# A change to a kernel

A Trainium2 kernel in raw Bass. Each change is traced through the code before it is run; then its result is given, and at the end why.

## The inputs

From the reference program:

~~~python
D_MODEL = 1024
BATCH = 1
SEQ = 512
DEPTH = 1
POOL_WIDTH = D_MODEL // 2
POOL_WINDOWS = (2, 4, 8, 16)
N_POOL_GROUPS = len(POOL_WINDOWS)
POOL_GROUP = POOL_WIDTH // N_POOL_GROUPS
N_HEADS = 8
HEAD_DIM = 64
ATTN_WIDTH = N_HEADS * HEAD_DIM
MOBA_BLOCK = 256
MOBA_TOPK = 3
Q_CHUNK = 32
D_FF = 4 * D_MODEL
N_BRANCHES = 2
IN_WIDTH = POOL_WIDTH + 3 * ATTN_WIDTH + N_BRANCHES * D_MODEL
EPS = 1e-6
NEG = -1e30
DEPTH_2 = 2
N_MIXERS = 2
N_DIFF_LAYERS = (DEPTH_2 + 1) // 2
N_SWA_LAYERS = DEPTH_2 // 2
DIFF_HEADS = 8
DIFF_HEAD_DIM = D_MODEL // DIFF_HEADS // 2
DIFF_Q_BLOCK = 128
SWA_Q_HEADS = 16
SWA_KV_HEADS = 4
SWA_GROUP = SWA_Q_HEADS // SWA_KV_HEADS
SWA_HEAD_DIM = D_MODEL // SWA_Q_HEADS
WINDOW = 128
SWA_BLOCK = WINDOW
ROPE_DIM = 64
ROPE_THETA = 10000.0
D_FF_2 = 2816
CONV_WIDTH = 3
PLE_DIM = 256
_drawn_inputs = setup_inputs
def setup_inputs(seed=0):
    out = dict(first_inputs(seed))
    for name, value in second_inputs(seed + 1).items():
        if name != "x":
            out[name + "_2"] = value
    return out
def setup_inputs(seed=0):
    import zlib
    import numpy as np
    out = dict(_drawn_inputs(seed))
    spreads = {}
    factors = {'norm_mix_pre': 3.202,
     'b_gate': 25.634,
     'pool_scale': 11.615,
     'norm_mix_post': 11.205,
     'norm_mlp_pre': 17.527,
     'norm_mlp_post': 13.638,
     'ple_norm_2': 52.101,
     'diff_lambda_2': 5.525,
     'diff_subln_2': 9.155,
     'swa_sinks_2': 29.904,
     'ffn_conv_b_2': 14.106,
     'attn_norm_2': 2.691,
     'ffn_norm_2': 5.331}
    for name, (base, spread) in spreads.items():
        noise = np.random.default_rng([zlib.crc32(name.encode()), seed]).standard_normal(out[name].shape)
        drawn = base * np.exp(spread * noise) if base else spread * noise
        out[name] = __import__('jax').numpy.asarray(drawn.astype(out[name].dtype))
    for name, factor in factors.items():
        out[name] = (out[name] * factor).astype(out[name].dtype)
    return out
~~~

## The kernel

This version passes the check below. Parts that the changes do not touch are left out, as marked.

~~~python
from contextlib import ExitStack
import numpy as np
import concourse.bass as bass
from concourse import mybir
F = mybir.dt.float32
R = mybir.dt.float32r
I32 = mybir.dt.int32
ACT = mybir.ActivationFunctionType
ALU = mybir.AluOpType
AX = mybir.AxisListType.X
S = 512
HALF = 256
# ... lines 13 to 38 left out
    def mark(self, key, by=1):
        self.n += by
        self.at[key] = self.n
        return self.sem, by
class Lane:
    def __init__(self, e):
        self.e, self.seen = e, {}
    def wait_ge(self, signal, key):
        value = 0 if isinstance(self.e, Count) else signal.at[key]
        if self.seen.get(signal.name, 0) < value:
            self.seen[signal.name] = value
            self.e.wait_ge(signal.sem, value)
class Count:
    def wait_ge(self, *a, **k):
        return self
# ... lines 54 to 56 left out
class Pool:
    def __init__(self, views):
        self.views, self.free = dict(enumerate(views)), [(i, ()) for i in range(len(views))]
    def get(self):
        assert self.free, "no buffer is free"
        i, events = self.free.pop(0)
        return i, self.views[i], tuple(events)
    def release(self, i, *events):
        self.free.append((i, events))
# ... lines 66 to 72 left out
        self.free = [x for x in self.free if x[0] < first]
        assert len(gone) == len(self.views) - first
        for i, _ in gone:
            del self.views[i]
        return tuple(t for _, ts in gone for t in ts)
# ... lines 78 to 94 left out
class Machine:
    def __init__(self, nc, ctx):
        def sb(name, shape, dt):
            return ctx.enter_context(nc.sbuf_tensor(name, shape, dt))
        self.ra = sb("ra", [128, 32, 2, S], R)
# ... lines 100 to 106 left out
        self.rope = sb("rope", [128, 2, S], F)
        self.ident = sb("ident", [128, 128], F)
        self.ones = sb("ones", [128, 2], F)
        self.vec = sb("vec", [128, NV], F)
        self.sm = sb("sm", [128, 96], F)
        self.gbuf = sb("gbuf", [128, 4, S], F)
        self.cr = sb("cr", [128, S], F)[:, :]
        self.sr = sb("sr", [128, S], F)[:, :]
        self.banks = [ctx.enter_context(nc.psum_tensor(f"b{i}", [128, S], F)) for i in range(8)]
        self.parked = nc.dram_tensor("parked", (2, 128, NC, S), F, kind="Internal").ap()
        self.turned = nc.dram_tensor("turned", (2, 4, 128, S), F, kind="Internal").ap()
# ... lines 118 to 121 left out
    def sig(self, name):
        return self.signals.setdefault(name, Signal(name))
    def hl(self, i):
        return self.ra[:, i, 0, :], self.ra[:, i, 1, :]
# ... lines 126 to 137 left out
def sync_program(e, m, table):
    w = Lane(e)
    for n, (kind, a) in enumerate(table):
        if kind == "load":
            landed, dst, src, before = a
            for t in before:
# ... lines 144 to 152 left out
            w.wait_ge(*copied)
            e.dma_start(dst, src).then_inc(*parked.mark(n, 16))
        elif kind == "store":
            dst, src, scaled, stored = a
            w.wait_ge(*scaled)
            e.dma_start(dst, src).then_inc(*stored.mark(n, 16))
        elif kind == "put_away":
            dst, src, before, away = a
# ... lines 161 to 166 stand in the diff
                w.wait_ge(*t)
            for j in range(4):
                e.dma_start(dst[32 * j:32 * j + 32], src[j]).then_inc(*moved.mark(n, 16))
        elif kind == "stored":
            w.wait_ge(*a)
def gpsimd_program(e, m, table):
    w = Lane(e)
    w_high, w_low, low, els = (m.sig(k) for k in ("w_high", "w_low_p", "low_p", "elem_p"))
    for n, (kind, a) in enumerate(table):
# ... lines 176 to 181 left out
        elif kind == "split":
# ... lines 183 to 185 left out
            e.tensor_tensor(wl, src, wh.bitcast(F), ALU.subtract).then_inc(*w_low.mark(n))
        elif kind == "rest" and a[4] == "p":
            dl, dh, src, rounded = a[:4]
            w.wait_ge(*rounded)
            e.tensor_tensor(dl, src, dh.bitcast(F), ALU.subtract).then_inc(*low.mark(n))
        elif kind == "sum_square" and a[3] == "p":
            q, squared, sum_ready, _, total = a
# ... lines 193 to 195 left out
        elif kind == "rope" and a[6] == "p":
            sh, t1, sr = a[0], a[1], a[5]
            w.wait_ge(m.sig("rope_v"), (n, 0))
            w.wait_ge(*a[9])
            e.tensor_tensor(sh, sh, sr, ALU.mult).then_inc(*els.mark((n, 0)))
            w.wait_ge(m.sig("rope_v"), (n, 1))
            w.wait_ge(els, (n, 0))
            e.tensor_tensor(t1, t1, sh, ALU.add).then_inc(*els.mark(n))
        elif kind == "silu":
            z, y, conv = a
            w.wait_ge(m.sig("act"), n)
            e.tensor_tensor(y, y, z, ALU.mult).then_inc(*els.mark(n))
        elif kind == "normalize" and a[2] == "p":
            p, su, _, inverse = a
            w.wait_ge(*inverse)
            e.tensor_scalar(p, p, su, 1.0, ALU.mult, ALU.mult).then_inc(*els.mark(n))
def scalar_program(e, m, table):
    w = Lane(e)
    w_high, high, square, act, soft = (m.sig(k) for k in ("w_high", "high", "square", "act", "soft_a"))
    for n, (kind, a) in enumerate(table):
# ... lines 216 to 299 left out
        elif kind == "lambda":
            z, landed = a
            w.wait_ge(m.sig("stat_v"), (n, 1))
# ... lines 303 to 319 left out
def tensor_program(e, m, table):
    w = Lane(e)
    mm, score, turned, pv, stat, w_high = (m.sig(k) for k in ("mm", "score", "turned", "pv", "stat_t", "w_high"))
    for n, (kind, a) in enumerate(table):
# ... lines 324 to 349 left out
        elif kind == "score":
            b, nk, c0, (qh, ql), row, (kh, kl), i, lo, free, high, ready, _ = a
            for t in free + high:
                w.wait_ge(*t)
            ps = m.banks[b][:, c0:c0 + nk]
            rr, qs, ks = slice(row, row + 64), slice(128 * i, 128 * i + 128), slice(lo, lo + nk)
            e.matmul(ps, qh[rr, qs], kh[rr, ks], start=True, stop=False)
            for t in ready:
# ... lines 358 to 363 stand in the diff
                w.wait_ge(*t)
            for q in range(blocks):
                x = e.transpose(m.banks[b][:, 128 * q:128 * q + 128], src[:, 128 * q:128 * q + 128], m.ident[:, :])
            x.then_inc(*turned.mark(n))
        elif kind == "pv":
            (vh, vl), pt, parts, b, high, ready = a[:6]
            for t in high:
                w.wait_ge(*t)
            for k, (kt, lo, hi) in enumerate(parts):
                e.matmul(m.banks[b][:, lo:hi], vh[:, 128 * kt:128 * kt + 128], pt[0][:, kt, lo:hi], start=k == 0,
                         stop=False, skip_group_check=True)
            for t in ready:
                w.wait_ge(*t)
            for k, (kt, lo, hi) in enumerate(parts):
                vs, dst = slice(128 * kt, 128 * kt + 128), m.banks[b][:, lo:hi]
                e.matmul(dst, vl[:, vs], pt[0][:, kt, lo:hi], start=False, stop=False, skip_group_check=True)
                x = e.matmul(dst, vh[:, vs], pt[1][:, kt, lo:hi], start=False, stop=k == len(parts) - 1,
                             skip_group_check=True)
            x.then_inc(*pv.mark(n))
        elif kind == "pv_moved":
            (vh, vl), pt, b, high, ready = a
# ... lines 385 to 389 left out
            for t in ready:
# ... lines 391 to 394 left out
            x.then_inc(*pv.mark(n))
        elif kind == "pv_halves":
            v, pt, parts, b, high, ready, begins, ends = a
            for t in high:
                w.wait_ge(*t)
            for k, (kt, lo, hi) in enumerate(parts):
                e.matmul(m.banks[b][:, lo:hi], v[:, 256 * kt:256 * kt + 128], pt[0][:, kt, lo:hi],
                         start=begins and k == 0, stop=False, skip_group_check=True)
            for t in ready:
                w.wait_ge(*t)
            for k, (kt, lo, hi) in enumerate(parts):
                x = e.matmul(m.banks[b][:, lo:hi], v[:, 256 * kt:256 * kt + 128], pt[1][:, kt, lo:hi], start=False,
                             stop=ends and k == len(parts) - 1, skip_group_check=True)
            x.then_inc(*pv.mark(n))
# ... lines 409 to 429 left out
        elif kind == "pool_mm":
# ... lines 431 to 433 left out
            ps = m.banks[b][:, :]
            e.matmul(ps, pwh[:, cs], gh, start=True, stop=False)
            e.matmul(ps, pwh[:, cs], gl, start=False, stop=False)
            e.matmul(ps, pwl[:, cs], gh, start=False, stop=True).then_inc(*mm.mark((n, 0)))
def vector_program(e, m, table):
    w = Lane(e)
    evac, low, soft, els, stat, rope = (m.sig(k) for k in ("evac", "low_v", "soft_v", "elem_v", "stat_v", "rope_v"))
    banks = m.banks
    for n, (kind, a) in enumerate(table):
# ... lines 443 to 445 left out
        elif kind == "rest" and a[4] == "v":
            dl, dh, src, rounded = a[:4]
            w.wait_ge(*rounded)
            e.tensor_tensor(dl, src, dh.bitcast(F), ALU.subtract).then_inc(*low.mark(n))
        elif kind == "input_low":
# ... lines 451 to 454 left out
            e.scalar_tensor_tensor(out=ul, in0=src, scalar=g, in1=uh.bitcast(F), op0=ALU.mult,
                                   op1=ALU.subtract).then_inc(*low.mark(n))
        elif kind == "sum_square" and a[3] == "v":
            q, squared, sum_ready, _, total = a
# ... lines 459 to 461 left out
        elif kind == "columns":
            D, col, sm_free, eps, ps = a[2], a[3], a[4], a[5], banks[a[6]]
            nb = a[0][0][0].shape[-1] // 128
            x, y, s, u = ps[:, 16:16 + nb], m.sm[:, col:col + nb], ps[:, 32:32 + nb], m.sm[:, col + 4:col + 4 + nb]
            w.wait_ge(m.sig("stat_t"), n)
            for t in sm_free:
                w.wait_ge(*t)
            if eps is None:
                e.tensor_scalar(x, ps[:, 0:nb], 1.0 / D, EPS, ALU.mult, ALU.add).then_inc(*stat.mark((n, 0)))
# ... lines 471 to 496 left out
        elif kind == "angles":
# ... lines 498 to 527 left out
            x.then_inc(*rope.mark(n))
        elif kind == "sine":
            dst, r, reduced, which = a
            if which:
                w.wait_ge(m.sig("act"), n)
                e.tensor_scalar(dst, dst, m.vc("sgn", 0), None, ALU.mult).then_inc(*rope.mark(n))
# ... lines 534 to 579 left out
        elif kind == "add_half":
            ps, other, copied = a
            w.wait_ge(*copied)
            e.tensor_tensor(ps, ps, other, ALU.add).then_inc(*evac.mark(n))
# ... lines 584 to 588 left out
        elif kind in ("turn_low", "out_low"):
            dl, dh, src, rounded = a
            w.wait_ge(*rounded)
            e.tensor_tensor(dl, src, dh.bitcast(F), ALU.subtract).then_inc(*low.mark(n))
# ... lines 593 to 607 left out
        elif kind == "rope":
# ... lines 609 to 612 left out
            e.stream_shuffle(sh, banks[b][:, :], SWAP).then_inc(*rope.mark((n, 0)))
# ... lines 614 to 616 left out
            e.tensor_tensor(t1, banks[b][:, :], cr, ALU.mult).then_inc(*rope.mark((n, 1)))
            if eng == "v":
                w.wait_ge(rope, (n, 0))
                e.tensor_tensor(sh, sh, sr, ALU.mult).then_inc(*rope.mark((n, 2)))
                w.wait_ge(rope, (n, 2))
                e.tensor_tensor(t1, t1, sh, ALU.add).then_inc(*rope.mark(n))
# ... lines 623 to 654 left out
        elif kind == "residual_norm":
            b, y, hk, gain, rb, y_done, free = a
            ps = banks[b][:, :]
# ... lines 658 to 661 left out
            e.tensor_tensor(ps, y, banks[STB][:, :], ALU.mult).then_inc(*els.mark((n, 0)))
# ... lines 663 to 673 left out
        elif kind == "accumulate":
            dst, b, mm_done, before = a
            w.wait_ge(*mm_done)
            w.wait_ge(*before)
            e.tensor_tensor(dst, banks[b][:, :], dst, ALU.add).then_inc(*evac.mark(n))
        elif kind == "lambda":
# ... lines 680 to 687 left out
            w.wait_ge(m.sig("act"), n)
# ... lines 689 to 694 left out
        elif kind == "fold_rope":
# ... lines 696 to 699 left out
            e.tensor_tensor(m.cr, m.rope[:, 0, :], m.rb[:, :], ALU.mult).then_inc(*rope.mark((n, 0)))
            e.tensor_tensor(m.sr, m.rope[:, 1, :], m.rb[:, :], ALU.mult).then_inc(*rope.mark(n))
# ... lines 702 to 714 left out
        elif kind == "conv_two":
# ... lines 716 to 722 left out
            if times is not None:
                gate, gated = times
                w.wait_ge(els, (n, 1))
                w.wait_ge(*gated)
                e.tensor_tensor(y, y, gate, ALU.mult).then_inc(*els.mark(n))
# ... lines 728 to 744 left out
            e.tensor_tensor(hk, hk, banks[b][:, 0:HALF], ALU.mult).then_inc(*els.mark(n))
def piece_time(n):
    return 0.16 + 0.53 * n / S
PSUM_READS = ("scaled_out", "scaled_q", "relu", "gated", "accumulate", "residual", "out_copy", "out_scale", "final",
              "out_low", "pool_scale")
def duration(kind, engine, a):
    if engine == "pe":
        if kind == "mm":
# ... lines 753 to 758 stand in the diff
            return 2.74
        if kind in ("pv", "pv_halves"):
            return sum((3 if kind == "pv" else 2) * max(0.109, 0.0133 + (hi - lo) / 2400.0) for _, lo, hi in a[2])
        if (kind == "columns" and a[0][0][0].shape[-1] == HALF) or (kind == "spread" and a[4] == 2):
            return 0.45
        return 0.9
    if kind in ("scaled_half", "final") or (kind in ("sigmoid", "times", "residual", "square_of", "input_high", "sum_square")
                                            and a[0].shape[-1] == HALF):
        return 0.75 if engine == "gp" else piece_time(HALF)
    if engine == "sp":
        return 2.8 if kind == "put_away" else 5.2
    if kind in ("round", "rest") and a[0].shape[-1] == 2 * S:
        return dict(ac=1.1, ve=1.25, gp=2.7)[engine]
    if engine == "gp":
        return 0.6 if kind == "normalize" else 2.6 if kind == "rope" else 1.35
# ... lines 774 to 779 left out
    if kind in ("row_max", "mask_min", "exp", "normalize", "turn_high", "turn_low", "combine"):
# ... lines 781 to 785 left out
    if kind in ("reciprocal", "sum_ratio", "sink_column", "eps_sums"):
# ... lines 787 to 789 left out
    if kind in ("rope", "residual_norm", "fold_rope", "lambda"):
# ... lines 791 to 796 left out
class Schedule:
    def __init__(self, m, A, out, units):
        self.m, self.plan, self.units, self.rows = m, units, [], []
        self.last = {}
        self.clock = dict(pe=0.0, ve=0.0, ac=0.0, gp=0.0, sp=0.0)
        self.begun, self.ended = [], {}
        build(self, m, A, out)
    def row(self, kind, *args):
        self.rows.append((kind, args))
        self.begun.append(self.time_of(args))
        return len(self.rows) - 1
    def time_of(self, events):
        if isinstance(events, tuple):
            if len(events) == 2 and isinstance(events[0], Signal):
                name, key = events[0].name, events[1]
# ... lines 812 to 816 left out
    def done(self, engine, name, key):
        n = key[0] if isinstance(key, tuple) else key
        kind, args = self.rows[n]
        start = max(self.clock[engine], self.begun[n] + 0.06)
        took = duration(kind, engine, args)
        self.begun[n] = self.ended[(name, key)] = start + took
        self.clock[engine] = start + max(0.06, took - (0.0 if engine in ("pe", "gp") else 2.2 if engine == "sp" else 0.09))
        self.last[engine] = (self.m.sig(name), key)
        return self.last[engine]
    def now(self, engine):
        return (self.last[engine],) if engine in self.last else ()
class Flow:
    def __init__(self, sc):
        self.sc, self.products, self.waiting = sc, None, []
    def add(self, process):
        step = next(process, None)
        if step is not None:
            self.waiting.append((*step, process))
# ... lines 835 to 837 left out
    def run(self, products):
        self.products = products
        sc, more = self.sc, True
        while self.waiting or more:
# ... lines 842 to 846 left out
            now = sc.clock["pe"]
# ... lines 848 to 855 left out
            before = len(self.waiting)
            if more:
                step = next(self.products, "end")
# ... lines 859 to 861 left out
                if step != "idle" or len(self.waiting) != before:
# ... lines 863 to 865 left out
def build(sc, m, A, out):
    h, fa, sm, banks, vec, hl, vc = m.h, m.fa, m.sm, m.banks, m.vec, m.hl, m.vc
    row, done, now, plan = sc.row, sc.done, sc.now, sc.plan
    rope, cr, sr = m.rope, m.cr, m.sr
# ... lines 870 to 874 left out
    bank_free = [()] * 8
# ... lines 876 to 885 left out
    def put_weights(k):
        slot = k % NP
        name, i = plan[k]
        sig = m.sig(f"raw{slot}")
# ... lines 890 to 914 left out
    launch = flow.add
# ... lines 916 to 928 left out
        return sorted(lb, key=lambda b: float("inf") if bank_free[b] is None else sc.time_of(tuple(bank_free[b])))
    def high_of(lows):
        return tuple(sc.rows[n][1][3] if sc.rows[n][0] in ("rest", "input_low", "turn_low", "out_low") else (signal, n)
                     for signal, n in lows)
# ... lines 933 to 940 left out
    def linear(name, G, K, rhs, ntiles, evac, lb, first=0):
        kk = 4 // G
        base = first * K // 4
        for g in range(ntiles // G):
            got = banks_of(lb, G)
            while got is None:
                yield "idle"
                got = banks_of(lb, G)
            bs, freed = got
            for ku in range(K // kk):
                unit = next_unit(name, base + g * (K // kk) + ku)
                for q in range(kk):
                    k = ku * kk + q
                    while rhs(k) is None:
                        yield "idle"
                    places = tuple((b, (q * G + j) * 128) for j, b in enumerate(bs))
                    multiply(unit, places, rhs(k), freed, k == 0, k == K - 1,
                             lambda j, b, t: evac(first + g * G + j, b, t))
                    freed = ()
                    yield
# ... lines 961 to 976 left out
    T = Pool([m.tmp[:, i, :] for i in range(NT)])
# ... lines 978 to 986 left out
        for i, _ in gone:
            del T.views[i]
        return tuple(t for _, ts in gone for t in ts)
    def parts_of(dst, src, made, eng, free, tell, scale=1.0):
        dh, dl = dst
        yield 0, "ac", lambda: (*made, *free())
        hi = done("ac", "high", row("round", dh, src, tuple(made), tuple(free()), scale))
        yield 0, eng, lambda: (hi,)
        n = row("rest", dl, dh, src, hi, eng)
        tell(done("ve", "low_v", n) if eng == "v" else done("gp", "low_p", n))
# ... lines 997 to 1000 left out
        bank_free[bank] = stat["cols"][col] = (done("ve", "stat_v", n),)
# ... lines 1002 to 1004 left out
        bank_free[bank] = None
# ... lines 1006 to 1010 left out
    def square(x, src, made, then=None):
# ... lines 1012 to 1019 left out
        i, q, free = T.get()
# ... lines 1021 to 1027 left out
        eng = "v" if x["left"] == 1 else x["sums"] or ("p" if sc.clock["gp"] + 0.5 < sc.clock["ve"] else "v")
# ... lines 1029 to 1051 left out
        bank_free[STB] = (x["rb"],)
    def scaled(x, b, tok, need=3):
        yield 0, "v", lambda: (tok, x["rb"]) if x["rb"] and len(T.free) >= need else None
        i, z, free = T.get()
        v = done("ve", "evac", row("scaled_out", z, b, x["rb"], free, tok))
        bank_free[b] = stat["rb_use"] = (v,)
# ... lines 1058 to 1060 left out
        sig = m.sig(f"in{nin[0]}")
# ... lines 1062 to 1092 left out
        ps, g = banks[b][:, :], vc(gain[0], gain[1] + k)
# ... lines 1094 to 1100 left out
        bank_free[b] = (x["tok"][k][0], h_tok[k][0])
# ... lines 1102 to 1106 left out
        (i0, ang, f0), (i1, n1, f1), (i2, nh, f2), (i3, r, f3) = (T.get() for _ in range(4))
        v = load(ang.bitcast(I32), A["pos"], *f0)
        before = (*f1, *f2, *f3)
        for step in range(16):
# ... lines 1111 to 1161 left out
    def heads(n, VT, span, O, PTb, P_of, p_done, rank0, per, tbk, last_scored, last_tbk):
# ... lines 1163 to 1178 left out
        def turns_of(t):
            for i in range(4):
# ... lines 1181 to 1187 left out
                lo, hi = span(i)
# ... lines 1189 to 1196 left out
        def products_of(t):
            for g, (blocks, parts) in enumerate(groups):
# ... lines 1199 to 1206 left out
                ready = (*vt, *(small[(t, i)] for i in blocks))
# ... lines 1208 to 1223 left out
    def heads_moved(n, VT, O, PTb, P_of, p_done, rank):
        raised = [m.ra[:, PTb + 2 * z:PTb + 2 * z + 2, :, :].rearrange("p a b c -> p (a b c)") for z in range(2)]
        pt = [x.rearrange("p (i j k a) -> p k i j a", i=4, j=4, k=4) for x in raised]
        flipped, away, moved, low, used = {}, {}, {}, {}, {}
# ... lines 1228 to 1239 left out
        def put_away(t, i):
            yield 0, "sp", lambda: (flipped[(t, i)],)
            before = (flipped[(t, i)], *([moved[(t - 2, i // 2)]] if t > 1 else []))
            away[(t, i)] = done("sp", f"away{i}", row("put_away", m.turned[t % 2, i], fa[:, 4 + i, :], before,
                                                      m.sig(f"away{i}")))
        def move_of(t):
            for half, eng in enumerate("vp"):
                def before():
# ... lines 1248 to 1256 left out
                def tell(y, half=half):
                    low[(t, half)] = y
# ... lines 1259 to 1280 left out
    def attention_pairs(npairs, Q, KT, VT, span, c0, sinks, mask_of, slope, O, PTb, norm_on, steps):
# ... lines 1282 to 1285 left out
        def soft(t, i, b, score):
# ... lines 1287 to 1289 left out
            yield 0, "ve", lambda: (score, *made)
            n = row("mask_min", x["p"][:, 0:wide], banks[b][:, c0(i):c0(i) + wide], mk, slope(t), nm, score,
# ... lines 1292 to 1304 left out
            else:
                yield 0, "gp", lambda: (r,)
                p_done[(t, i)] = done("gp", "elem_p", row("normalize", p, su, norm_on, r))
        def scores(p):
            for step in steps:
                def need():
                    if len(PB.free) < 2 * len(step) or None in (bank_free[sbk[0]], bank_free[sbk[1]]):
# ... lines 1312 to 1315 left out
                yield 8 * p + 2 * step[0], "pe", need
                if sinks and p + step[0] == 0:
                    sinks(0, sbk[0])
                    sinks(1, sbk[1])
                bs = rot(sbk), rot(sbk)
                made = {}
                for i in step:
                    lo, hi = span(i)
                    nk = hi - lo
                    for t, b in zip((2 * p, 2 * p + 1), bs):
                        k, buf, free = PB.get()
                        nm, su = (sm[:, 24 + 4 * k + z:25 + 4 * k + z] for z in range(2))
# ... lines 1328 to 1335 stand in the diff
                        made[t] = done("pe", "score", n)
                for i in step:
                    for t, b in zip((2 * p, 2 * p + 1), bs):
                        launch(soft(t, i, b, made[t]))
            scored.add(p)
            if p + 1 < npairs:
                launch(scores(p + 1))
        def P_of(t, i, freed=None):
            x = tile[(t, i)]
            if freed:
                PB.release(x["k"], freed)
# ... lines 1347 to 1350 left out
    def attention_diff(n, Q, KT, VT, span, O, PTb):
# ... lines 1352 to 1355 left out
        def soft(t, i, bs, score):
# ... lines 1357 to 1359 left out
            yield 0, "ve", lambda: (score[0],)
            for c, b in enumerate(bs):
                nm = sm[:, 24 + 4 * k + c:25 + 4 * k + c]
                v = done("ve", "soft_v", row("row_max", nm, b, score[c], ()))
                parts.append((b, (a, pb)[c], nm, su[c], v, ((*x["free"], *sum1_free.get(t % 2, ())), ())[c]))
# ... lines 1365 to 1368 left out
            sum1_tok[t] = sum1_tok.get(t, ()) + (e,)
# ... lines 1370 to 1375 left out
        def scores(t):
            for i2 in (0, 2):
# ... lines 1378 to 1385 left out
                for i in (i2, i2 + 1):
                    lo, hi = span(i)
                    k, a, free = PB.get()
                    bs, score = [], []
                    for c in range(2):
                        b = rot(wide_sbk)
                        qh, ql, _, qt = Q(t)
                        kh, kl, _, kt_ = KT(t)
# ... lines 1394 to 1397 left out
                        score.append(done("pe", "score", r))
                    tile[(t, i)] = dict(k=k, p=a, free=free,
                                        su=(sum1(t, i), sm[:, 26 + 4 * k:27 + 4 * k]))
                    made.append((t, i, bs, score))
# ... lines 1402 to 1406 left out
        def P_of(t, i, freed=None):
            x = tile[(t, i)]
            if freed:
                PB.release(x["k"], freed)
# ... lines 1411 to 1413 left out
    qk_tok = {}
    always = lambda: True
    def v_tile(x, dst, key, gate, halves=True, tbk=tbk):
        def process(b, tok):
            i, z, v = yield from scaled(x, b, tok, 5)
            yield 0, "pe", lambda: (v, *bank_free[tbk[0]]) if gate() and bank_free[tbk[0]] is not None else None
            tb = rot(tbk)
            t = done("pe", "turned", row("turn", tb, z, 4, bank_free[tb], (v,)))
            T.release(i, t)
            bank_free[tb] = None
            yield 0, "ac", lambda: (t,)
            (vh, vl), src = hl(dst), banks[tb][:, :]
            if halves:
                (vh, vl), src = halves_of(dst), src.rearrange("p (k f) -> p k f", f=64)
            hi = done("ac", "high", row("turn_high", vh, src, t, ()))
            yield 0, "ve", lambda: (hi,)
            lo = done("ve", "low_v", row("turn_low", vl, vh, src, hi))
            bank_free[tb] = qk_tok[key] = (lo,)
        return lambda _, b, tok: launch(process(b, tok))
    t_cr = [None]
    def fold(x, before):
        yield 0, "v", lambda: (x["rb"], *t_rope) if x["rb"] and len(t_rope) == 2 else None
        t_cr[0] = done("ve", "rope_v", row("fold_rope", x["rb"], (*t_rope, *before)))
        stat["rb_use"] = (t_cr[0],)
    def rope_tile(dst, key, scale=1.0, gate=always, free=lambda: now("pe"), eng="p", low="p"):
        def process(b, tok):
            yield 0, "v", lambda: (tok, t_cr[0]) if t_cr[0] and len(T.free) >= 5 else None
            i, sh, f1 = T.get()
            j, t1, f2 = T.get()
            n = row("rope", sh, t1, b, tok, cr, sr, eng, f1, f2, t_cr[0])
            bank_free[b] = (done("ve", "rope_v", (n, 1)),)
            g = done("ve", "rope_v", n) if eng == "v" else done("gp", "elem_p", n)
            T.release(i, g)
            yield 0, "ac", lambda: (g,) if gate() else None
            def tell(y):
                T.release(j, y)
# ... lines 1450 to 1455 stand in the diff
    def halves_of(slot):
        x = m.ra[:, slot, :, :].rearrange("p a b -> p (a b)").rearrange("p (k z f) -> p z k f", z=2, f=64)
        return x[:, 0, :, :], x[:, 1, :, :]
    def O1(t, pv_done):
        j, r = t // 2, 64 * (t % 2)
        oh, ol = (z[r:r + 64, :] for z in hl(OO + j))
        src, other = banks[obk][r:r + 64, :], banks[obk][64 - r:128 - r, :]
        yield 0, "ac", lambda: (pv_done,)
# ... lines 1464 to 1471 left out
        lo = done("ve", "low_v", row("out_low", ol, oh, src, hi))
        bank_free[obk] = (lo,)
        o_tok[j] = o_tok.get(j, ()) + (lo,)
# ... lines 1475 to 1481 left out
    def rhs_a(blk):
        return lambda k: (*hl(a_slot(blk, k)), a_tok[(blk, k)]) if (blk, k) in a_tok else None
    def small_consts():
        yield 0, "v", lambda: () if len(T.free) > 4 else None
        i, z, free = T.get()
        n = row("lambda", z, load(z[:, 0:256], A["lam"], *free))
        done("ac", "act", n)
        T.release(i, done("ve", "stat_v", n))
    pts, parked = {}, {}
    def layer_input(l, k, free):
        yield 0, "ac", lambda: () if len(T.free) > 4 else None
        i, z, f = T.get()
        t_p = load(z, A["p"][l][:, k, :], *f)
        def tell(y):
            T.release(i, y)
            pts[(l, k)] = (y,)
        yield from parts_of(hl(24 + k), z, (t_p,), "v", lambda: free, tell)
    def park(l):
        def f(j, b, tok):
            def process():
                yield 0, "ac", lambda: (tok,) if len(T.free) > 2 else None
                i, z, free = T.get()
                c = done("ac", "act", row("copy_out", z, b, tok, free))
                bank_free[b] = (c,)
                sig = m.sig(f"parked{l}{j}")
                n = row("park", m.parked[l][:, j, :], z, c, sig)
                sc.begun[n] += 3.0
                parked[(l, j)] = (sig, n)
                T.release(i, (sig, n))
# ... lines 1511 to 1515 left out
    OO = X0 + 6
    def first_block():
        nonlocal OO
        QK, VV, OO, PY, PT1 = X0, X0 + 4, X0 + 6, X0 + 10, X0 + 14
# ... lines 1520 to 1528 left out
        def qk_tile(j, which, gain):
            def process(b, tok):
                gate = lambda: j < 2 or j - 2 in scored
                if gain is None:
                    i, z, v = yield from scaled(u, b, tok, 5)
                else:
                    yield 0, "v", lambda: (tok, u["rb"]) if u["rb"] and len(T.free) >= 5 else None
                    i, z, free = T.get()
                    v = done("ve", "evac", row("scaled_q", z, b, gain, u["rb"], free, tok))
                    bank_free[b] = stat["rb_use"] = (v,)
                yield 0, "ac", lambda: (v,) if gate() else None
                def tell(y):
                    T.release(i, y)
                    qk_tok[("qk"[which], j)] = (y,)
                yield from parts_of(hl(QK + (j % 2) * 2 + which), z, (v,), "p", lambda: now("pe"), tell)
            return lambda _, b, tok: launch(process(b, tok))
        def pool_in(g):
            def process(b, tok):
                i0, x, v = yield from scaled(u, b, tok, 5)
                yield 0, "v", lambda: (v,) if len(T.free) > 3 else None
                (i1, y1, f1), (i2, y2, f2) = T.get(), T.get()
                src, dst, oth, free = x, y1, y2, (*f1, *f2)
                for r in range(g + 1):
                    yield 0, "v", lambda: (v,)
                    v = done("ve", "elem_v", row("double", dst, src, 1 << r, v, free))
                    src, dst, oth, free = dst, oth, dst, ()
                yield 0, "v", lambda: (v,)
                v = done("ve", "elem_v", row("mean", dst, src, x, g, v))
                def tell(y):
                    for i in (i0, i1, i2):
                        T.release(i, y)
                    p_in[g] = (y,)
                yield from parts_of(hl(PY + g), dst, (v,), "p", tuple, tell)
            return lambda _, b, tok: launch(process(b, tok))
        qs = lambda j: vc("qs", j)
# ... lines 1564 to 1575 left out
        evac_first = (v_tile(u, VV, ("v", 0), always), qk_tile(0, 0, qs(0)), qk_tile(0, 1, None), pool_in(0))
        yield from linear("w_first", 4, 8, rhs_u, 4, lambda j, b, t: evac_first[j](0, b, t), [0, 1, 2, 3])
        lb = [6, 5, 0, 1]
        for j in range(1, 4):
            gate = lambda j=j: j < 2 or 2 * j - 3 in heads_used
            for name, ev in (("w_q", qk_tile(j, 0, qs(j))), ("w_k", qk_tile(j, 1, None)),
                             ("w_v", v_tile(u, VV + j % 2, ("v", j), gate))):
                yield from linear(name, 1, 8, rhs_u, 1, ev, lb, first=j - 1)
                if lb[-1] == 5:
                    lb = LB2
# ... lines 1586 to 1588 left out
        def pool_weights():
# ... lines 1590 to 1592 left out
            def tell(y):
                T.release(i, y)
                pw_tok.append(y)
# ... lines 1596 to 1608 left out
            def tell(y):
                T.release(i, y)
                pool_done[g] = (y,)
# ... lines 1612 to 1617 left out
                def process():
                    i, z, v = yield from scaled(u, b, tok, 4)
                    yield 0, "ac", lambda: (v,)
                    sg[(base, j)] = (i, z, done("ac", "act", row("sigmoid", z, vc("b_gate", base + j), v)))
# ... lines 1622 to 1624 left out
            def process():
                yield 0, "v", lambda: (tok, sg[(0, j)][2]) if (0, j) in sg else None
                i, z, g = sg[(0, j)]
                v = done("ve", "evac", row("gated", z, b, tok, g))
                sg[(1, j)] = (i, z, v)
                bank_free[b] = (v,)
            launch(process())
        def evac_ba(j, b, tok):
            def process():
                yield 0, "v", lambda: (tok, sg[(8, j)][2], sg[(1, j)][2]) if (8, j) in sg and (1, j) in sg else None
                i, z, g = sg[(8, j)]
                i0, z0, v0 = sg[(1, j)]
                v = done("ve", "evac", row("gated", z, b, tok, g))
                bank_free[b] = (v,)
                w = done("ve", "elem_v", row("merge", z, z0, v, v0))
                T.release(i0, w)
                def tell(y):
                    T.release(i, y)
                    m_tok[j] = (y,)
                yield from parts_of(hl(MM[j]), z, (w,), "v", lambda: t_heads, tell)
# ... lines 1645 to 1701 left out
                def process():
                    if blk == 0:
                        yield 0, "ac", lambda: (tok,) if len(T.free) > 1 else None
                        i, z, free = T.get()
                        c = done("ac", "act", row("copy_out", z, b, tok, free))
                        bank_free[b] = (c,)
                        yield 0, "v", lambda: (c, u2["rb"]) if u2["rb"] else None
                        v = done("ve", "evac", row("relu", z, z, u2["rb"], (), c))
                        stat["rb_use"] = (v,)
                    else:
                        yield 0, "v", lambda: (tok, u2["rb"]) if u2["rb"] and len(T.free) > 1 else None
                        i, z, free = T.get()
                        v = done("ve", "evac", row("relu", z, banks[b][:, :], u2["rb"], free, tok))
                        bank_free[b] = stat["rb_use"] = (v,)
                    yield 0, "ac", lambda: (v,)
                    s = done("ac", "act", row("square_relu", z, v))
                    def tell(y):
                        T.release(i, y)
                        a_tok[(blk, q)] = (y,)
                    yield from parts_of(hl(a_slot(blk, q)), z, (s,), "v", lambda: a_free[blk - 2], tell)
# ... lines 1722 to 1751 left out
        yield from layer_projection(1, [b for b in LB7 if b in (2, 6, 3)])
# ... lines 1753 to 1764 left out
        QK, VV, OO, PT2 = X0, X0 + 4, X0 + 6, X0 + 14
        o_tok2 = {}
        rhs_u = rhs_of(u)
        free0 = now("pe")
# ... lines 1769 to 1788 left out
            def tell(y):
                T.release(i, y)
                o_tok2[t] = (y,)
# ... lines 1792 to 1797 left out
        evac_first = (v_tile(u, VV, ("v2", 0), always, False, wide_tbk), rope_tile(QK, ("q2", 0), 0.125, low="v", free=lambda: free0),
                      rope_tile(QK + 1, ("k2", 0), eng="v", low="v", free=lambda: free0),
                      rope_tile(QK + 2, ("q2", 1), 0.125, free=lambda: free0))
        yield from linear("d_first", 4, 8, rhs_u, 4, lambda j, b, t: evac_first[j](0, b, t), [0, 1, 2, 3])
        lb = [6, 5, 0, 1]
# ... lines 1803 to 1815 left out
    def ffn2(l, u, slots, nxt_gain):
# ... lines 1817 to 1836 left out
                def process():
                    i, z, v = yield from scaled(u, bk, tok, 4)
                    yield 0, "ac", lambda: (v,) if T.free and (not val or (b, q) in gv) else None
                    iy, y, f2 = T.get()
                    c = done("ac", "act", row("conv_one", y, z, mid, cb, v, f2))
                    yield 0, "v", lambda: (c, gv[(b, q)][2]) if val else (c,)
                    n = row("conv_two", y, z, left, right, c, gv[(b, q)][1:] if val else None)
                    x = done("ve", "elem_v", n)
                    if val:
                        T.release(i, (m.sig("elem_v"), (n, 1)))
                        T.release(gv[(b, q)][0], x)
                        def tell(w):
                            T.release(iy, w)
                            a_tok[(b, q)] = (w,)
                        free = lambda: heads_end if b == 5 else a_free[b - 2]
                        yield from parts_of(hl(slot_of(b, q)), y, (x,), "v", free, tell)
                    else:
                        yield 0, "ac", lambda: (x,)
                        n = row("silu", z, y, x)
                        done("ac", "act", n)
                        gv[(b, q)] = (iy, y, done("gp", "elem_p", n))
                        T.release(i, gv[(b, q)][2])
# ... lines 1859 to 1919 left out
        def evac_pg(j, b, tok):
            def process():
                z = banks[b][:, :]
                yield 0, "v", lambda: (tok, pn["rb"]) if pn["rb"] else None
                v = done("ve", "evac", row("scaled_out", z, b, pn["rb"], (), tok))
                stat["rb_use"] = (v,)
                yield 0, "ac", lambda: (v,)
                s = done("ac", "act", row("sigmoid", z, None, v))
                yield 0, "v", lambda: (s, pl[j])
                v = residual_in_bank(b, j, done("ve", "elem_v", row("times", z, y_chunk(j), s, pl[j])))
                if nxt_gain is None:
                    def scale(_):
                        h_tok[j] = bank_free[b] = (done("ac", "high", row("input_high", h[:, j, :], z, vc("final", j), (v,),
                                                                          ())),)
                    yield from square(nx, z, v, scale)
                else:
                    yield from input_in_bank(nx, j, nxt_gain, ub_free, b, v)
# ... lines 1937 to 1945 left out
        def gate_half(z, j, b, tok, sl):
            part = half_sum[z]
            ps = banks[b][:, 0:HALF]
# ... lines 1949 to 1965 left out
            eng = "p" if sc.clock["gp"] + 0.3 < sc.clock["ve"] else "v"
# ... lines 1967 to 1974 left out
        def root_half(z, sl, more):
# ... lines 1976 to 1984 left out
            if more:
                T.release(more[0], *now("pe"))
# ... lines 1987 to 1998 left out
        for z in range(2):
            sl = slice(HALF * z, HALF * z + HALF)
            for j in range(4, 8):
# ... lines 2002 to 2006 left out
                for k in range(NC):
                    if z == 0 and k % 4 == 0:
                        units[(j, k // 4)] = next_unit(f"p_g{l}1", 2 * (j - 4) + k // 4)
                    uh, ul, ready = rhs_of(pn)(k)
                    multiply(units[(j, k // 4)], ((b, 128 * (k % 4)),), (uh[:, sl], ul[:, sl], ready), freed, k == 0,
                             k == NC - 1, lambda _, bk, t: launch(gate_half(z, j, bk, t, sl)))
# ... lines 2013 to 2015 left out
    def second_block_sliding(u, crsr_free):
        nonlocal OO
        QK, KK, VV, PT3 = X0, X0 + 2, X0 + 4, X0 + 6
        OO = 0
        rhs_u = rhs_of(u)
        free0 = now("pe")
        t_cr[0] = None
        launch(fold(u, crsr_free))
        masked = now("ve")
        t_band = (load(m.mask[:, 0:384], A["band"], *masked), load(m.mask[:, 385:641], A["band"][:, 0:256], *masked))
        n = row("zero_columns", masked)
        t_band += (done("ve", "soft_v", n),)
        sunk = {}
        def sinks(t, b):
            sunk[t] = (done("ve", "soft_v", row("sink_column", b, t, bank_free[b])),)
            bank_free[b] = sunk[t]
        def mask_of(t, i):
            lo = (128, 0, 0, 385)[i]
# ... lines 2034 to 2045 stand in the diff
        o_tok.clear()
        attention_pairs(8, Q3, K3, V3, lambda i: (max(0, 128 * i - 128), min(S, 128 * i + 256)),
# ... lines 2048 to 2059 stand in the diff
        yield from outputs("s_o", lambda k: (*hl(OO + k), o_tok[k]), lambda k: len(o_tok.get(k, ())) == 2,
                           lambda: 7 in scored, residual_to(("ffn", 8), nxt, now("pe")), True, LB3, LB3)
        return nxt
    def whole():
        u = yield from first_block()
        u = yield from second_block_diff(u)
        u, back = yield from ffn2(0, u, U_B, ("attn", 8))
        u = yield from second_block_sliding(u, back)
# ... lines 2068 to 2070 left out
def lay(w, G):
    K, N = w.shape
# ... lines 2073 to 2077 left out
def lay_outputs(a, name, w, early):
    for z, stage in enumerate("abcd"):
        a[name + stage] = lay(w[256 * z:256 * z + 256], 2)
# ... lines 2081 to 2083 left out
def half_interleave(w):
    K, N = w.shape
# ... lines 2086 to 2090 left out
def shape_constants():
# ... lines 2092 to 2096 left out
    qs = (2.0 ** (hd + 1 - 3)).astype(np.float32)
# ... lines 2098 to 2105 left out
    return invf, sgn, qs, icnt, alibi, band
def layout(i):
    i = {k: np.asarray(v) for k, v in i.items()}
    invf, sgn, qs, icnt, alibi, band = shape_constants()
# ... lines 2110 to 2169 left out
~~~

## The check

Each version is built for the chip and then run in the instruction-level simulator with its race detector on. The run must end, and the outputs must be finite and agree with the reference within bounds. A version can fail by a data race, a semaphore race, a deadlock, NaN or inf, wrong values, a read of memory that it has not written, or a refusal by the build. The simulator fills memory that was never written with NaN and refuses most reads of bytes that still belong to an earlier tile. The race detector takes semaphore waits and drains, with what follows from them, as order. Queue order serves between TensorE's matmuls and transposes, except in the row-tile case below; on another engine it does not order a compute instruction's write after an earlier compute instruction's read, whatever the distance. It also counts as data races, when nothing orders them, two engines on one PSUM bank and 32-partition quadrant, reads included; two matmuls from different row tiles of one tiling mode into one bank and quadrant; and two Pool instructions in which different Q7 cores both read or both write the same 16 partitions, the cores being counted from each operand's start partition. A wait on an engine's compute instruction covers its earlier compute instructions. Most reads of SBUF or PSUM bytes last written under another tensor's name are refused, padding included.

## Change 1, to the kernel above

~~~diff
--- before.py
+++ after.py
@@ -161,6 +161,12 @@
             for t in before:
                 w.wait_ge(*t)
             e.dma_start(dst, src).then_inc(*away.mark(n, 16))
+        elif kind == "stack":
+            moves, before, stacked = a
+            for t in before:
+                w.wait_ge(*t)
+            for dst, src in moves:
+                e.dma_start(dst, src).then_inc(*stacked.mark(n, 16))
         elif kind == "move":
             dst, src, before, moved = a
             for t in before:
@@ -358,6 +364,14 @@
                 w.wait_ge(*t)
             e.matmul(ps, ql[rr, qs], kh[rr, ks], start=False, stop=False)
             e.matmul(ps, qh[rr, qs], kl[rr, ks], start=False, stop=True).then_inc(*score.mark(n))
+        elif kind == "score_stacked":
+            b, nk, c0, (qh, ql), k, i, lo, free, ready = a
+            for t in free + ready:
+                w.wait_ge(*t)
+            ps = m.banks[b][:, c0:c0 + nk]
+            qs, ks = slice(128 * i, 128 * i + 128), slice(lo, lo + nk)
+            e.matmul(ps, qh[:, qs], k[:, ks], start=True, stop=False)
+            e.matmul(ps, ql[:, qs], k[:, ks], start=False, stop=True).then_inc(*score.mark(n))
         elif kind == "turn":
             b, src, blocks, free, made = a
             for t in free + made:
@@ -753,6 +767,8 @@
             return (0.68 if a[2][0].shape[-1] == S else 0.36) * len(a[5])
         if kind == "score":
             return (3 * (0.012 + a[1] / 2400.0) + (0.33 if a[11] else 0.0)) if a[4] == 0 else 0.04
+        if kind == "score_stacked":
+            return 2 * (0.0133 + a[1] / 2400.0)
         if kind == "turn":
             return 0.03 + 0.11 * a[2]
         if kind == "pv_moved":
@@ -1328,8 +1344,12 @@
                         qh, ql, rw, qt = Q(t)
                         kh, kl, krow, kt_ = KT(t)
                         assert rw == krow
-                        n = row("score", b, nk, c0(i), (qh, ql), rw, (kh, kl), i, lo, bank_free[b] or (),
-                                high_of((*qt, *kt_)), (*qt, *kt_), i == step[0])
+                        if kl is None:
+                            n = row("score_stacked", b, nk, c0(i), (qh, ql), kh, i, lo, bank_free[b] or (),
+                                    (*qt, *kt_))
+                        else:
+                            n = row("score", b, nk, c0(i), (qh, ql), rw, (kh, kl), i, lo, bank_free[b] or (),
+                                    high_of((*qt, *kt_)), (*qt, *kt_), i == step[0])
                         bank_free[b] = None
                         wide = mask_of(t, i)[0].shape[-1]
                         tile[(t, i)] = dict(k=k, p=buf, free=free, nm=nm, su=su, wide=wide, nb=nk // 128, last=i == step[-1])
@@ -1450,6 +1470,28 @@
                 qk_tok[key] = (y,)
             yield from parts_of(hl(dst), t1, (g,), low, free, tell, scale)
         return lambda _, b, tok: launch(process(b, tok))
+    def stacked_rope(key, stage, free, moves, sig, gate=always, eng="p", low="p"):
+        def carry(low_done, read):
+            yield 0, "sp", lambda: (low_done, *read)
+            x = done("sp", sig, row("stack", moves, (low_done, *read), m.sig(sig)))
+            free[stage] = qk_tok[key] = (x,)
+        def process(b, tok):
+            yield 0, "v", lambda: (tok, t_cr[0]) if t_cr[0] and len(T.free) >= 5 else None
+            i, sh, f1 = T.get()
+            j, t1, f2 = T.get()
+            n = row("rope", sh, t1, b, tok, cr, sr, eng, f1, f2, t_cr[0])
+            bank_free[b] = (done("ve", "rope_v", (n, 1)),)
+            g = done("ve", "rope_v", n) if eng == "v" else done("gp", "elem_p", n)
+            T.release(i, g)
+            yield 0, "ac", lambda: (g, *free[stage]) if gate() and free[stage] is not None else None
+            before, free[stage], read = free[stage], None, now("pe")
+            def tell(y):
+                T.release(j, y)
+                launch(carry(y, read))
+            yield from parts_of((stage_of(stage)[:, 0, :], stage_of(stage)[:, 1, :]), t1, (g,), low, lambda: before, tell)
+        return lambda _, b, tok: launch(process(b, tok))
+    def stage_of(stage):
+        return rope[:, :, :].bitcast(R) if stage == "rope" else m.ra[:, stage, :, :]
     o_tok = {}
     def parts_of_head(slot, t):
         return m.ra[:, slot, :, :].rearrange("p a b -> p (a b)")[:, 128 * (t % 2):]
@@ -2034,12 +2076,25 @@
             return m.mask[:, lo:(385, 385, 385, 642)[i]], (*t_band, *sunk[t])
         def kv_of(t):
             return (t // 2) // 4
+        def q_slot(t):
+            return (OO + 6, QK)[t // 2 % 2] + t % 2
         def Q3(t):
-            j = t // 2
-            return (*hl(QK + j % 2), 64 * (t % 2), qk_tok[("q3", j)]) if ("q3", j) in qk_tok else None
+            return (*hl(q_slot(t)), 0, qk_tok[("q3", t // 2)]) if ("q3", t // 2) in qk_tok else None
         def K3(t):
             g = kv_of(t)
-            return (*hl(KK + g), 64 * (t % 2), qk_tok[("k3", g)]) if ("k3", g) in qk_tok else None
+            return (m.ra[:, KK + g, t % 2, :], None, 0, qk_tok[("k3", g)]) if ("k3", g) in qk_tok else None
+        halves = (slice(0, 64), slice(64, 128))
+        stage_free = {"rope": (), **{OO + z: free0 for z in range(4)}}
+        def k_tile(g, eng):
+            x = stage_of(OO + g)
+            moves = [(m.ra[halves[r if z == 0 else 1 - r], KK + g, r, :], x[halves[r], z, :]) for r in range(2)
+                     for z in range(2)]
+            return stacked_rope(("k3", g), OO + g, stage_free, moves, f"stackedk{g}", eng=eng, low="v")
+        def q_tile(j, gate):
+            stage = OO + 2 + j if j < 2 else "rope"
+            moves = [(m.ra[halves[z], q_slot(2 * j + r), :, :], stage_of(stage)[halves[r], :, :]) for r in range(2)
+                     for z in range(2)]
+            return stacked_rope(("q3", j), stage, stage_free, moves, f"stacked{j % 2}", gate)
         def V3(t):
             g = kv_of(t)
             return (parts_of_head(VV + g, t), qk_tok[("v3", g)]) if ("v3", g) in qk_tok else None
@@ -2048,12 +2103,12 @@
                         lambda i: (128, 0, 0, 128)[i], sinks, mask_of, lambda t: 0.125, O1, PT3, "p",
                         ((0,), (1,), (2,), (3,)))
         evac_first = [v_tile(u, VV + g, ("v3", g), always) for g in range(2)]
-        evac_first += [rope_tile(KK + g, ("k3", g), free=lambda: free0, eng="pv"[g], low="v") for g in range(2)]
+        evac_first += [k_tile(g, "pv"[g]) for g in range(2)]
         yield from linear("s_first", 4, 8, rhs_u, 4, lambda j, b, t: evac_first[j](0, b, t), LB7)
         lb = [b for b in (6, 5) if b in LB7[:3]] + LB3
         for j in range(8):
             gate = lambda j=j: j < 2 or j - 2 in scored
-            yield from linear("s_q", 1, 8, rhs_u, 1, rope_tile(QK + j % 2, ("q3", j), 1.0, gate), lb, first=j)
+            yield from linear("s_q", 1, 8, rhs_u, 1, q_tile(j, gate), lb, first=j)
             if lb[0] not in (6, 5):
                 lb = LB3
         nxt = norm(U_B)
~~~

### Trace

**Step 1. Hunks in order.**
- `sync_program`: new kind "stack" waits `before`, then issues one DMA per move, each adding 16 to `stacked`.
- `tensor_program`: "score_stacked" issues two matmuls into `m.banks[b][:, c0:c0 + nk]`, over 128 partitions.
- `duration`: a time for the new kind.
- `scores(p)`: chooses "score_stacked" when `kl is None`.
- `stacked_rope`, `carry`, `stage_of`: the rope result is rounded and split into a stage (an `ra` slot or `m.rope`), then DMA'd into its slot.
- Sliding block: `q_slot`, `Q3`, `K3`, `stage_free`, `k_tile`, `q_tile`. Stages are slots 0 to 3 (`OO = 0`) and "rope". Q goes to slots 6, 7 and X0, X0+1. K goes to X0+2, X0+3. Semaphores are `stackedk0`, `stackedk1`, `stacked0`, `stacked1`.
- The call sites use `k_tile` and `q_tile`.

**Step 2. Is the stacked product the right sum?** For K with r=0, z=0 puts the high part of rows 0..63 in partitions 0..63, and z=1 puts its low part in 64..127. For r=1, high goes to 64..127 and low to 0..63. Q for head 2j+r copies `stage[halves[r], :, :]` into both halves, high and low planes together. The two matmuls give qh·kh + qh·kl + ql·kh + ql·kl. The old kind lacked only the last, tiny term. The head-to-row choice agrees: old row `64 * (t % 2)`, new plane `t % 2`. Values hold.

**Step 3. Shapes and dtypes.** A Q move is 64 × 2 × 512 on both sides, and a K move is 64 × 512. Partitions are taken from dim 0 on both sides. `rope` is float32 [128, 2, 512] and is seen as `R` by a bitcast; the destination is `R` too, so no cast takes place. The matmul has K = 128, M = 128 and nk at most 384, inside one bank. `assert rw == krow` sees 0 and 0. No new SBUF is taken.

**Step 4. Counts.** Four DMAs give 64, and `mark(n, 16)` overwrites `at[n]`, so the key holds the total. On `stacked0`, j=0 means 64, j=2 means 128, and j=6 means 256. Can the j=2 increments meet a wait meant for j=0? The j=2 DMA waits `read = now("pe")`, taken after `gate()` requires `0 in scored`, and those scores have themselves waited for 64. For the last trip, j=7 waits for PE after the scores of pair 5. Distinct totals are separated by waits.

**Step 5. The "rope" stage.** It starts at `()`. Its first write is for j=2. `fold_rope` reads `m.rope` on VectorE. The j=2 round waits `g` from Pool, which waited `(n, 1)` on `rope_v`, later than the fold. For j=3, `free[stage] is not None` holds the process back until the j=2 carry is recorded, and `before`, passed to `parts_of`, makes ScalarE wait for the full count. `m.cr` and `m.sr` are separate tensors. The line `before, free[stage], read = free[stage], None, now("pe")` closes this reuse.

**Step 6. Q in slots 6 and 7 against the attention output.** `O1` writes `hl(OO + j)`. Q of heads 12 and 13 is in slots 6 and 7. Output j=6 goes to slot 6 after the pv of head 12, which needs every block of head 12 scored. Slot 7 receives output only after the pv of head 14. TensorE completes matmuls in program order, so `pv_done` covers the earlier score reads. Even j refills wait for `now("pe")`. No conflict appears here.

**Step 7. Stages in slots 0, 2 and 3 against the output.** Output j=0 overwrites slot 0, the stage of K tile 0. Scores of head 0 wait `qk_tok[("k3", 0)]`, the full `stackedk0` count, so the DMA has finished reading before any pv. Slots 2 and 3 stage Q for j=0 and j=1. Heads 0 to 3 waited `stacked0` and `stacked1` before outputs j=2 and j=3. These three are ordered.

**Step 8. Slot 1, the stage of K tile 1.** `k_tile(1, "v")` rounds into slot 1, and `carry` issues four DMAs reading it, signalling `stackedk1` up to 64. Who waits for that count? `free[OO + 1]` is never consulted again. The other holder is `qk_tok[("k3", 1)]`, read by `K3(t)` with `kv_of(t) = (t // 2) // 4`, which is 1 only for t ≥ 8.

Output j=1 belongs to heads 2 and 3. `O1` takes `oh, ol` from `hl(OO + 1)`, which is slot 1, and its printed gate is `(pv_done,)`. Heads 2 and 3 use K tile 0, so PE has waited `stackedk0`, `stacked0` and `stacked1`, and not `stackedk1`.

**Step 9. Could scores of head 8 come before the output of head 2?** Q for j=4 is gated on pair 2 being scored, and score buffers must be released by `P_of` as pv proceeds. The printed lines tie no pv of heads 2 or 3 to pair 4. Some of the `O1` lines (1464 to 1471) are left out; they are unchanged by the diff, and the new semaphore name occurs only in the new helper.

**Step 10. Does the SP queue order it?** The `stackedk1` DMAs are probably issued before those of `stacked1`, for which PE does wait. The Trainium skill's page "DMA: Bandwidth & Descriptors" says completion is not FIFO per issuing engine and that the ordering available is the completion semaphore. It does add that, on one queue of one SDMA engine, a later completion implies that the earlier one has finished reading. That favours real timing, but a detector that counts semaphore waits has none for this pair. The later SP waits are on `low_done` and PE, not on `stackedk1`. The read of slot 1 by DMA and its overwrite by ScalarE and VectorE have no wait between them.

**Step 11. Remaining places.** K and Q destinations wait `low_done` and PE, the readers of those slots. Every "stack" wait names an earlier row, so no cycle arises. `bank_free` is handled as in `rope_tile`. All 128 partitions of each destination are written by the four moves, so nothing unwritten is read.

**Step 12. Weighing.** One fault stands: the K tile 1 stage in slot 1 is reused for output j=1 without a wait on `stackedk1`. The distance in time is large, so values would likely stay right, and the race detector would be what reports it. What remains uncertain is whether it credits DMA order on one queue, and whether an omitted line orders the pair. The forecast is a data race on `ra` slot 1.

Verdict before the run: it fails with a data race (chance of passing: 32 in 100).

### Result

The version was refused by the build.

~~~text
ValueError: only gpsimd can initiate dmas that cast (dtypes that differ, or float32r to float32r), but attempted to cast in_=AP(tensor=SBTensorHandle(name='ra', shape=VecI64([128, 32, 2, 512]), dtype=dt.float32r, base_partition=0, manual_sbuf_range=None, manual_base_name=None, donated_from=None), offset=0, ap=[[32768, 64], [1, 512]], const_val=None, runtime_checks=(), dep_tracking_offset=None) to out=AP(tensor=SBTensorHandle(name='ra', shape=VecI64([128, 32, 2, 512]), dtype=dt.float32r, base_partition=0, manual_sbuf_range=None, manual_base_name=None, donated_from=None), offset=16384, ap=[[32768, 64], [1, 512]], const_val=None, runtime_checks=(), dep_tracking_offset=None)
  line 2221, in kernel: program(nc, aps, out)
  line 90, in program: block.sync(lambda e: sync_program(e, m, table))
  line 90, in <lambda>: block.sync(lambda e: sync_program(e, m, table))
  line 169, in sync_program: e.dma_start(dst, src).then_inc(*stacked.mark(n, 16))
~~~

## Trying a fix

The message refuses a DMA on the sync queue whose two sides are both float32r, since that pair counts as a cast and only gpsimd may issue one. Both APs are in `ra`. A slot is 2 * 512 = 1024 elements, so the source at offset 0 is slot 0, plane 0, and the destination at 16384 is slot 16, plane 0, each 64 partitions by 512. That is the first move of `k_tile(0, "p")`: `OO = 0`, destination `KK`. The added line `e.dma_start(dst, src)` in "stack" set it off; step 3 of the trace wrongly took equal dtypes as enough. The repair names both sides float32, which keeps the rounded bits. Done in the "stack" branch, it covers every K and Q move, including those from `m.rope`, which `stage_of` also shows as float32r. The other printed DMA issuers are unchanged.

~~~diff
--- before.py
+++ after.py
@@ -167,5 +167,5 @@
                 w.wait_ge(*t)
             for dst, src in moves:
-                e.dma_start(dst, src).then_inc(*stacked.mark(n, 16))
+                e.dma_start(dst.bitcast(F), src.bitcast(F)).then_inc(*stacked.mark(n, 16))
         elif kind == "move":
             dst, src, before, moved = a
~~~

Both sides of every stack move become float32, so the sync queue sees a plain copy of the same bytes; counts and space stay the same. The build stopped before any race check, so a second fault may show: slot 1 is overwritten by output without a direct wait on `stackedk1`. The later `stacked1` writes on the same queue probably order that read, if each shares its ring. A check on float32r operands written by a float32 DMA is a smaller risk. Chance of passing: 64 in 100.

The patched version passed the check.

The run confirms that "stack" builds and passes once both views are float32; it was not run on a chip. The patch cures the fault, adds no wait and gives up no overlap or part of the change. One line serves all K and Q moves, and the code shows no other place to mend. The forecast's "without a direct wait on `stackedk1`" guesses at left-out lines of `O1`, and the pass does not show what orders slot 1.

## Why change 1 failed

The deciding rule is that only gpsimd may start a DMA that casts. The Trainium skill's page "DMA: Bandwidth & Descriptors" agrees: a float32r source is read as float32, so a float32r destination always casts. Before the change, `rope_tile` had ScalarE and a compute engine write `hl(dst)` directly through `parts_of`, so these K and Q parts never passed through a DMA.

On a chip. The build refuses this version, so no program exists and nothing reaches a chip.

The trace in hindsight. Step 3 went wrong: "the destination is `R` too, so no cast takes place". The printed `R` of `ra`, the `.bitcast(R)` in `stage_of` and the issuing queue, together with the DMA page's float32r rule, gave the refusal before the run.

Steps 8 to 10 and step 12 forecast a race on slot 1 between the DMA reads of K tile 1 and the output of heads 2 and 3. The patched version keeps that stage, those semaphores and that reuse, and the check with the race detector on reported nothing. So step 12's "One fault stands" is false as a forecast of this check.

Step 10 says that a detector counting semaphore waits "has none for this pair". That does not rule out order that follows from a wait on another count. Within one queue of one DMA engine, a later packet's write comes after an earlier packet's read, so the wait on `stacked1` can cover the earlier read where the packets share that queue and engine. Across engines nothing is ordered. Whether this or a left-out line orders the pair is not settled by the printed lines. Even a true race would have come second, since a build refusal precedes every simulated access.

To carry over. When a change adds a DMA from a sync or scalar queue that touches float32r tensors, check the dtype of both views after every bitcast: float32r to float32r counts as a cast and is refused there, while float32 views of the same bytes were accepted here.
